# A change to a kernel

A Trainium2 kernel in Tile. Each change is traced through the code before it is run; then its result is given, and at the end why.

## The inputs

From the reference program:

~~~python
D_MODEL = 1024
BATCH = 1
SEQ = 2048
DEPTH = 1
N_META = 16
GRID_W = 64
HEAD_DIM = 128
N_Q_HEADS = 4
N_KV_HEADS = 2
Q_GROUP = N_Q_HEADS // N_KV_HEADS
ATTN_W = N_Q_HEADS * HEAD_DIM
KV_W = N_KV_HEADS * HEAD_DIM
N_FOURIER_GROUPS = 4
FOURIER_GROUP_W = 128
FOURIER_W = N_FOURIER_GROUPS * FOURIER_GROUP_W
MIX_W = ATTN_W + FOURIER_W
IN_PROJ_W = ATTN_W + 2 * KV_W + FOURIER_W
D_FF = 4 * D_MODEL
Q_BLOCK = 128
ROPE_THETA = 10000.0
ROPE_AXIS_DIM = HEAD_DIM // 2
RMS_EPS = 1e-6
kernel_name = 'hymba_axial_gqa_fnet_encoder_block'
_drawn_inputs = setup_inputs
def setup_inputs(seed: int = 0) -> dict:
    key = jax.random.key(seed)
    ks = jax.random.split(key, 16)
    f32 = jnp.float32
    def gain(k, shape):
        return 1.0 + 0.02 * jax.random.normal(k, shape, f32)
    x = jax.random.normal(ks[0], (BATCH, SEQ, D_MODEL), f32)
    meta_tokens = jax.random.normal(ks[1], (N_META, D_MODEL), f32)
    g_mix = gain(ks[2], (DEPTH, D_MODEL))
    w_in = jax.random.normal(ks[3], (DEPTH, D_MODEL, IN_PROJ_W), f32) * D_MODEL ** -0.5
    g_q = gain(ks[4], (DEPTH, HEAD_DIM))
    g_k = gain(ks[5], (DEPTH, HEAD_DIM))
    w_fourier = jax.random.normal(ks[6], (DEPTH, N_FOURIER_GROUPS, FOURIER_GROUP_W, FOURIER_GROUP_W), f32) * FOURIER_GROUP_W ** -0.5
    g_attn_out = gain(ks[7], (DEPTH, ATTN_W))
    g_fourier_out = gain(ks[8], (DEPTH, FOURIER_W))
    w_out = jax.random.normal(ks[9], (DEPTH, MIX_W, D_MODEL), f32) * MIX_W ** -0.5
    g_mlp = gain(ks[10], (DEPTH, D_MODEL))
    w_up = jax.random.normal(ks[11], (DEPTH, D_MODEL, D_FF), f32) * D_MODEL ** -0.5
    w_down = jax.random.normal(ks[12], (DEPTH, D_FF, D_MODEL), f32) * D_FF ** -0.5
    g_final = gain(ks[13], (D_MODEL,))
    return {'x': x, 'meta_tokens': meta_tokens, 'g_mix': g_mix, 'w_in': w_in, 'g_q': g_q, 'g_k': g_k,
            'w_fourier': w_fourier, 'g_attn_out': g_attn_out, 'g_fourier_out': g_fourier_out, 'w_out': w_out,
            'g_mlp': g_mlp, 'w_up': w_up, 'w_down': w_down, 'g_final': g_final}
def setup_inputs(seed=0):
    import zlib
    import numpy as np
    out = dict(_drawn_inputs(seed))
    spreads = {}
    factors = {'g_q': 5.227,
     'g_k': 4.577,
     'g_attn_out': 5.432,
     'g_fourier_out': 5.578,
     'g_mlp': 3.862,
     'g_final': 2.742}
    for name, (base, spread) in spreads.items():
        noise = np.random.default_rng([zlib.crc32(name.encode()), seed]).standard_normal(out[name].shape)
        drawn = base * np.exp(spread * noise) if base else spread * noise
        out[name] = __import__('jax').numpy.asarray(drawn.astype(out[name].dtype))
    for name, factor in factors.items():
        out[name] = (out[name] * factor).astype(out[name].dtype)
    return out
~~~

## The kernel

This version passes the check below. Parts that the changes do not touch are left out, as marked.

~~~python
import math
from contextlib import ExitStack
import numpy as np
import concourse.bass as bass
import concourse.tile as tile
from concourse import mybir
from concourse._compat import with_exitstack
F32 = mybir.dt.float32
R32 = mybir.dt.float32r
AF = mybir.ActivationFunctionType
ALU = mybir.AluOpType
AX = mybir.AxisListType
PSUM = bass.MemoryType.PSUM
DRAM = bass.MemoryType.DRAM
P = 128
D = 1024
SEQ = 2048
META = 16
L = SEQ + META
GRID = 64
HD = 128
NQ = 4
NKV = 2
NG = 4
FF = 4096
KT = D // P
NT = SEQ // P
HALF = L // 2
QUART = HALF // 2
REM = 96
MR = 96
CH = QUART // 2
# ... lines 33 to 45 stand in the diff
    return ap.bitcast(F32)
class Split:
    def __init__(self, nc):
        self.nc = nc
    def __call__(self, hi, lo, src, scale=None):
        nc = self.nc
        if scale is None:
            nc.scalar.copy(hi, src)
            nc.vector.tensor_tensor(lo, src, f32v(hi), op=ALU.subtract)
        else:
            nc.scalar.activation(hi, src, AF.Copy, scale=scale)
            nc.vector.scalar_tensor_tensor(lo, src, scale, f32v(hi), op0=ALU.mult, op1=ALU.subtract)
def mm3(nc, out, a, b, first, last, chain=False):
    nc.tensor.matmul(out, a[0], b[0], start=first, stop=False, skip_group_check=chain)
    nc.tensor.matmul(out, a[0], b[1], start=False, stop=False, skip_group_check=chain)
    nc.tensor.matmul(out, a[1], b[0], start=False, stop=last, skip_group_check=chain)
def ins_of(x):
    return getattr(x, "ins", x)
def bc(ap, shape):
    return ap.broadcast_to(shape)
LINE = 256
SMALL = 64
EDGE = 24
class Lines:
    def __init__(self, pool, small):
        self.pool, self.small = pool, small
    def release(self):
        self.pool.release()
    def tile(self, shape, dt, **kw):
        size = 4 * math.prod(shape[1:])
        if size <= SMALL:
            return self.small.tile(list(shape), dt, **kw)
        if size % LINE == 0:
            return self.pool.tile(list(shape), dt, **kw)
        n = -(-size // LINE) * LINE // 4
        t = self.pool.tile([shape[0], n], dt, **kw)[:, :math.prod(shape[1:])]
        return t if len(shape) == 2 else t.rearrange("p (a b) -> p a b", a=shape[1])
class Small:
    def __init__(self, pool):
        self.pool, self.slots = pool, {}
    def tile(self, shape, dt, tag, bufs=1, **kw):
        size = max(self.slots.get(tag, (0, 0))[1], -(-4 * math.prod(shape[1:]) // 32) * 32)
        self.slots[tag] = (bufs, size)
        return self.pool.tile(shape, dt, tag=tag, bufs=bufs, **kw)
# ... lines 90 to 94 left out
def encoder_block(ctx: ExitStack, tc: tile.TileContext, x, meta, w_in, w_f,
                  w_out, w_up, w_down, g_fin, g_cols, g_rows, c_id, c_rope, c_dft, c_even, c_odd, c_rem, out):
    nc = tc.nc
    split = Split(nc)
# ... lines 99 to 101 left out
    small = Small(ctx.enter_context(tc.tile_pool(name="small", bufs=1)))
    const = Lines(ctx.enter_context(tc.tile_pool(name="const", bufs=1)), small)
    dram = ctx.enter_context(tc.tile_pool(name="dram", bufs=1, space=DRAM))
# ... lines 105 to 107 left out
    ey = Lines(ctx.enter_context(tc.tile_pool(name="ey", bufs=1)), small)
    UA = ey.tile([P, NG, 1040], F32, name="UA", tag="e0")
    EV = ey.tile([P, NG, 1040], F32, name="EV", tag="e1")
    mid = Lines(tc.alloc_tile_pool(name="mid", bufs=1), small)
    edge = ctx.enter_context(tc.tile_pool(name="edge", bufs=1, side="right"))
    edge.tile([P, EDGE], F32, name="edge")
    tp = Lines(tc.alloc_tile_pool(name="p1", bufs=2, side="right"), small)
    wqk = Lines(tc.alloc_tile_pool(name="wqk", bufs=1, side="right"), small)
    wu = Lines(tc.alloc_tile_pool(name="wu", bufs=1, side="right"), small)
    trp = tc.alloc_tile_pool(name="trp", bufs=4, space=PSUM)
    xs = {}
    def load_x(j):
        rows = META if j == "m" else P
# ... lines 121 to 126 left out
    cols = small.tile([P, 24], F32, name="cols", tag="cols")
    nc.sync.dma_start(cols, g_cols)
    ident = const.tile([P, P], F32, name="ident")
    nc.sync.dma_start(ident, c_id)
# ... lines 131 to 138 left out
    def rstd_of(pool, ss, n, width, tag, rows=P):
        ms = pool.tile([P, n], F32, name="ms_" + tag, tag="ms_" + tag, bufs=2 if pool is tp else 4)
        nc.vector.tensor_scalar(ms[:rows], ss, 1.0 / width, EPS, op0=ALU.mult, op1=ALU.add)
# ... lines 142 to 144 left out
    q_d = [dram.tile([P, 2, NQ, 256], F32, name=f"q_d{b}") for b in range(8)]
    k_d = dram.tile([P, NKV, 2, SEQ + MR], F32, name="k_d")
    v_d = dram.tile([P, NKV, 2, NT, P], F32, name="v_d")
    v_n = dram.tile([P, NKV, NT, P], F32, name="v_n")
    v_m = dram.tile([MR, NKV, P], F32, name="v_m")
    h_d = [dram.tile([P, D], F32, name=f"h_d{t}") for t in range(NT)]
    def tbank(name, shape=(P, 512)):
        return trp.tile(list(shape), F32, name=name, tag="tr")
    def t2k(name, shape, dt=R32):
# ... lines 154 to 160 left out
    def split_w(k, c0):
        pool, w = (wu, 512) if c0 == 1024 else (wqk, 1024)
        if (k, w) not in W:
            W[k, w] = [pool.tile([P, w], R32, name=f"w{h}{w}_{k}") for h in "hl"]
        c = slice(c0 % 1024, c0 % 1024 + 512)
        split(W[k, w][0][:, c], W[k, w][1][:, c], raws.pop((k, c0)), c_mix(k))
    hT = {}
    LAST = SEQ // 256 - 1
    def norm_x(j, a):
        rows = META if j == "m" else P
# ... lines 171 to 177 left out
        nc.vector.tensor_tensor(sm[:rows], ss[:rows, 0:1], ss[:rows, 1:2], op=ALU.add)
        rs = rstd_of(tp, sm[:rows], 1, D, "x", rows)
        nc.scalar.activation(t[:rows], t[:rows], AF.Copy, scale=rs[:rows])
    def prep(j):
        for a in range(2):
            norm_x(j, a)
        if j == LAST:
            norm_x("m", 0)
            pm = tbank("pt_m", (P, KT, META))
        hT[j] = []
        for kk in range(KT // 2):
            yield
            ps = tbank(f"pt_{j}_{kk}")
            for i in range(2):
                for a in range(2):
                    k = 2 * kk + i
                    nc.tensor.transpose(ps[:, i * 256 + a * P:i * 256 + (a + 1) * P],
                                        xs[j, a][:, k * P:(k + 1) * P], ident)
            hi, lo = (t2k(f"ht{e}_{j}_{kk}", [P, 2, 256 + (META if j == LAST else 0)]) for e in "hl")
            split(hi[:, :, :256], lo[:, :, :256], ps.rearrange("p (i n) -> p i n", i=2))
            if j == LAST:
                if kk == 0:
                    for k in range(KT):
                        nc.tensor.transpose(pm[:, k, :], xs["m", 0][:META, k * P:(k + 1) * P], ident[:META, :META])
                split(hi[:, :, 256:], lo[:, :, 256:], pm[:, 2 * kk:2 * kk + 2, :])
# ... lines 203 to 207 left out
    def h_op(j, k, sl):
        if j == "m":
            return tuple(h[:, k % 4, :] for h in hT["m"][k // 4])
        hi, lo = hT[j][k // 2]
        return hi[:, k % 2, sl], lo[:, k % 2, sl]
    def spread_m():
        shape = [P, 2, MR // META, META]
        hT["m"] = []
        for kq in range(KT // 4):
            tiles = [t2k(f"ht{e}_m_{kq}", [P, 4, MR]) for e in "hl"]
            for i in range(2):
                for t, src, eng in zip(tiles, hT[LAST][2 * kq + i], (nc.scalar.copy, nc.vector.tensor_copy)):
                    eng(t[:, 2 * i:2 * i + 2].rearrange("p k (r n) -> p k r n", n=META),
                        bc(f32v(src[:, :, 256:]).rearrange("p k (r n) -> p k r n", r=1), shape))
            hT["m"].append(tiles)
    def w_op(k, c0, c1):
        w = W[k, 512 if c0 >= 1024 else 1024]
        c = slice(c0 % 1024, c0 % 1024 + c1 - c0)
        return w[0][:, c], w[1][:, c]
    def proj_u(j):
        n = 256 + META if j == LAST else 256
        n0 = META + 256 * j
        for cp in range(0, NG, 2):
# ... lines 231 to 234 left out
            for c in range(2):
                cc = 1024 + (cp + c) * P
                o = pss[c][:, 0] if j == LAST else pss[0][:, c]
                for k in range(KT):
                    mm3(nc, o, w_op(k, cc, cc + P), h_op(j, k, slice(0, n)), k == 0, k == KT - 1)
                yield
            for c, ps in enumerate(pss):
                g = slice(cp + c, cp + c + 1) if j == LAST else slice(cp, cp + 2)
                if j < 4:
                    nc.scalar.copy(UA[:, g, n0:n0 + 256], ps)
                    if j == 3:
                        nc.vector.tensor_tensor(EV[:, g, 1025:1032], UA[:, g, 1025:1032],
                                                UA[:, g, 1033:1040][:, :, ::-1], op=ALU.add)
                        nc.vector.tensor_tensor(UA[:, g, 1025:1032], UA[:, g, 1025:1032],
                                                UA[:, g, 1033:1040][:, :, ::-1], op=ALU.subtract)
                        nc.vector.tensor_copy(EV[:, g, 1032:1033], UA[:, g, 1032:1033])
                else:
                    if j == LAST:
                        nc.vector.tensor_copy(UA[:, g, 0:META], ps[:, :, 256:])
                        nc.vector.tensor_copy(EV[:, g, 0:1], ps[:, :, 256:257])
                    m1 = L - n0
                    r = slice(m1 - 255, m1 + 1)
                    y = ps[:, :, 0:256][:, :, ::-1]
                    nc.vector.tensor_tensor(EV[:, g, r], UA[:, g, r], y, op=ALU.add)
                    nc.vector.tensor_tensor(UA[:, g, r], UA[:, g, r], y, op=ALU.subtract)
    def proj_qkv(j, chunks=("q", "kv"), outer=False):
        n_a = 1 if j == "m" else 2
        rows = MR if j == "m" else P
        got = {}
        todo = [(c, a) for c in chunks for a in range(n_a)]
        if outer:
            for c, a in todo:
                got[c, a] = bank(f"p{c}_{j}_{a}")
            for k in range(KT):
                for c, a in todo:
                    c0 = 0 if c == "q" else 512
                    mm3(nc, got[c, a][:rows], h_op(j, k, slice(a * P, a * P + rows)), w_op(k, c0, c0 + 512),
                        k == 0, k == KT - 1)
            yield got
        else:
            for a in range(n_a):
                for c in chunks:
                    ps = got[c, a] = bank(f"p{c}_{j}_{a}")
                    c0 = 0 if c == "q" else 512
                    for k in range(KT):
                        mm3(nc, ps[:rows], h_op(j, k, slice(a * P, a * P + rows)), w_op(k, c0, c0 + 512),
                            k == 0, k == KT - 1)
                    yield got
    def post(j, a, pq, pkv):
        m = j == "m"
        rows = MR if m else P
        t = NT if m else 2 * j + a
# ... lines 287 to 289 left out
        for i in range(2):
            nc.gpsimd.tensor_tensor(cg[:rows, i], cs[:rows], gqk[:rows, i], op=ALU.mult)
        ss = tp.tile([P, 6], F32, name=f"sq_{t}", tag="sqs", bufs=2)
        qn = tp.tile([P, 6, P], F32, name=f"qn_{t}", tag="qn")
        t1 = tp.tile([P, 6, P], F32, name=f"t1_{t}", tag="t1", bufs=1)
        h0 = 4 if m else 0
# ... lines 296 to 300 left out
        for a0, a1, i in parts:
            ps = (pq if i == 0 else pkv)[:rows, :(a1 - a0) * P]
            shape = [rows, a1 - a0, P]
            nc.vector.tensor_tensor(qn[:rows, a0:a1], ps.rearrange("p (h e) -> p h e", e=P),
                                    bc(rs[:rows, a0 - h0:a1 - h0].rearrange("p (h o) -> p h o", o=1), shape),
                                    op=ALU.mult)
            nc.vector.tensor_tensor(t1[:rows, a0:a1], qn[:rows, a0:a1], bc(cg[:rows, i, 0:1, :], shape), op=ALU.mult)
            t2 = tp.tile([P, 4, P], F32, name=f"t2_{t}_{i}", tag="t2", bufs=1)
            v5 = lambda ap: ap.rearrange("p h (a s e) -> p h a s e", a=2, s=2)
            nc.vector.tensor_tensor(v5(t2[:rows, :a1 - a0]), v5(qn[:rows, a0:a1])[:, :, :, ::-1, :],
                                    bc(v5(cg[:rows, i, 1:2, :]), [rows, a1 - a0, 2, 2, 32]), op=ALU.mult)
            nc.vector.tensor_tensor(qn[:rows, a0:a1], t1[:rows, a0:a1], t2[:rows, :a1 - a0], op=ALU.add)
        vt = t2k(f"vt_{t}", [P, 2, 2, P])
        vr = tp.tile([P, 2, P], F32, name=f"vr_{t}", tag="vr", bufs=1)
        nc.scalar.copy(vr[:rows], pkv[:rows, 256:].rearrange("p (g e) -> p g e", g=2))
        if m:
            vs, hi = f32v(vt[:, :, 0, :]), vt[:, :, 1, :]
            nc.vector.memset(vs[:rows], 0.0)
            nc.scalar.copy(hi[:rows], vr[:rows])
            for o in (0, 32):
                nc.vector.tensor_copy(vs[o:o + META], f32v(hi[o:o + META]))
            nc.vector.tensor_tensor(vs[64:64 + META], vr[64:64 + META], f32v(hi[64:64 + META]), op=ALU.subtract)
            nc.sync.dma_start(v_m, vs[:rows])
        else:
            split(vt[:, :, 0, :], vt[:, :, 1, :], vr)
            nc.sync.dma_start(v_n[:, :, t, :], vr)
            nc.sync.dma_start(v_d[:, :, :, t, :].rearrange("p g l e -> p (g l) e"),
                              f32v(vt.rearrange("p g l e -> p (g l) e")))
        for _ in range(4 if j == 0 else 1):
            yield
        if not m:
            ps = tbank(f"ptq_{t}")
            for h in range(4):
                nc.tensor.transpose(ps[:, h * P:(h + 1) * P], qn[:, h, :], ident)
            qt = tp.tile([P, 2, NQ, P], R32, name=f"qt_{t}", tag="qt", bufs=1)
            v = ps.rearrange("p (h n) -> p h n", h=4)
            split(qt[:, 0], qt[:, 1], v)
            nc.sync.dma_start(q_d[t // 2].rearrange("p l h n -> p (l h) n")[:, :, (t % 2) * P:(t % 2 + 1) * P],
                              f32v(qt.rearrange("p l h n -> p (l h) n")))
        yield
        ps = tbank(f"ptk_{t}")
        for g in range(NKV):
            nc.tensor.transpose(ps[:, g * P:g * P + rows], qn[:rows, 4 + g, :], ident[:rows, :rows])
        kt = t2k(f"kt_{t}", [P, NKV, 2, P])
        v = ps[:, :NKV * P].rearrange("p (g n) -> p g n", g=2)[:, :, :rows]
        split(kt[:, :, 0, :rows], kt[:, :, 1, :rows], v)
        nc.sync.dma_start(k_d.rearrange("p g l n -> p (g l) n")[:, :, t * P:t * P + rows],
                          f32v(kt.rearrange("p g l n -> p (g l) n")[:, :, :rows]))
# ... lines 349 to 377 left out
    def chan_dft():
        for i in range(2):
            ps = bank(f"pcw{i}")
            nc.tensor.matmul(ps, cs_t[:, i, :], wf.rearrange("p g d -> p (g d)"), start=True, stop=True)
            nc.scalar.copy(cw[i].rearrange("p g d -> p (g d)"), ps)
    pend = []
    def fold(src, g):
        t = tp.tile([P, D], F32, name=f"fold{g}", tag="x", bufs=3)[:, :QUART]
        low, high = src[:, g, 0:QUART], src[:, g, QUART + 1:HALF + 1][:, ::-1]
        nc.vector.tensor_tensor(t, low, high, op=ALU.add)
        nc.vector.tensor_tensor(high, low, high, op=ALU.subtract)
        nc.scalar.copy(low, t)
    def fold_even(src, g):
        n, a, z = (CH, 0, QUART) if src is EV else (CH - 1, QUART + 1, HALF - 1)
        t = tp.tile([P, D], F32, name=f"folde{g}", tag="x", bufs=3)[:, :2 * n].rearrange("p (g n) -> p g n", g=2)
        g = slice(g, g + 2)
        low, high = src[:, g, a:a + n], src[:, g, z - n + 1:z + 1][:, :, ::-1]
        nc.vector.tensor_tensor(t, low, high, op=ALU.add)
        nc.vector.tensor_tensor(high, low, high, op=ALU.subtract)
        nc.scalar.copy(low, t)
    for j in range(LAST + 1):
# ... lines 399 to 412 left out
        else:
# ... lines 414 to 425 left out
            for n, got in enumerate(proj_qkv(j)):
# ... lines 427 to 433 left out
        for _ in nxt:
# ... lines 435 to 443 left out
    app = tc.alloc_tile_pool(name="app", bufs=1, space=PSUM)
    ap = Lines(tc.alloc_tile_pool(name="ap", bufs=1, side="right", reuse_waits="tile"), small)
    fp = Lines(tc.alloc_tile_pool(name="fp", bufs=1, reuse_waits="tile"), small)
    ap2 = Lines(tc.alloc_tile_pool(name="ap2", bufs=1, side="right", reuse_waits="tile"), small)
    TW = 2 * CH
    last_acts = []
    ROWS = _rows()
    def transform(tr):
# ... lines 452 to 461 left out
        for nt in range(len(full) + 1):
            rows = P if nt < len(full) else REM
            if nt < n_tab or rows == REM:
                raw = fp.tile([P, TW], F32, name=f"traw{tr}_{nt}", tag="traw", bufs=3)
                nc.sync.dma_start(raw[:rows], (c_even[tr, nt] if tr < 2 else c_odd[tr - 2, nt]) if rows == P else c_rem[tr])
                raw = raw.rearrange("p (c n) -> p c n", c=2)
                hi = fp.tile([P, 2, CHP], R32, name=f"thi{tr}_{nt}", tag="thi", bufs=T_BUFS[1])[:, :, :CH]
                with ExitStack() as behind:
                    for i in last_acts:
                        behind.enter_context(tc.issue_after(i))
                    nc.scalar.copy(hi[:rows], raw[:rows])
                    if rows == P:
                        lo = fp.tile([P, 2, CHP], R32, name=f"tlo{tr}_{nt}", tag="tlo", bufs=T_BUFS[0])[:, :, :CH]
                        nc.vector.tensor_tensor(lo, raw, f32v(hi), op=ALU.subtract)
                        tabs.append((hi, lo))
                    else:
                        nc.vector.tensor_tensor(hi[32:64], raw[32:64], f32v(hi[32:64]), op=ALU.subtract)
# ... lines 479 to 484 left out
            hi = fp.tile([P, NG, P], R32, name=f"ahi{tr}_{nt}", tag="ahi", bufs=T_BUFS[1])
            cp = nc.scalar.copy(hi[:rows], ps[:rows])
            if rows == P:
                lo = fp.tile([P, NG, P], R32, name=f"alo{tr}_{nt}", tag="alo", bufs=T_BUFS[0])
                nc.vector.tensor_tensor(lo, ps, f32v(hi), op=ALU.subtract)
                acts.append((hi, lo))
            else:
                sb = nc.vector.tensor_tensor(hi[64:96], ps[64:96], f32v(hi[64:96]), op=ALU.subtract)
                acts.append(hi)
                last_acts[:] = [ins_of(cp), ins_of(sb)]
        def product(g, c):
            ps = bank(f"py{tr}_{g}_{c}", (P, CH))
            for q in range(n_tab):
                hi, lo = acts[q + c * n_tab if tr < 2 else q]
                mm3(nc, ps, (hi[:, g, :], lo[:, g, :]), (tabs[q][0][:, c], tabs[q][1][:, c]), q == 0, False)
# ... lines 500 to 512 left out
    def fourier():
        for par in range(2):
            pc = transform(2 * par)
            yield
            C = {}
            for g in range(NG):
                for c in range(2):
                    ps = pc(g, c)
                    C[g, c] = fp.pool.tile([P, CHP], F32, name=f"C{par}_{g}_{c}", tag="C", bufs=8)[:, :CH]
                    nc.scalar.copy(C[g, c], ps)
# ... lines 523 to 525 left out
            for g in range(NG):
                for c in range(2):
# ... lines 528 to 532 left out
                    nc.vector.tensor_tensor(t[:, g, col:col + n:step], C[g, c][:, m0:], ps[:, m0:], op=ALU.subtract)
# ... lines 534 to 536 left out
                    (t, col, _, n), = y_runs(par, e0, e1 + 1)
                    nc.vector.tensor_tensor(t[:, g, col:col + n:step][:, ::-1], C[g, c][:, :m1], ps[:, :m1], op=ALU.add)
                yield
    def misc(name, shape=(P, 512)):
        return app.tile(list(shape), F32, name=name, tag="misc")
    KVG = {}
    KC = 4 * P
    KCP = 640
    def load_k(b, g):
        kts = []
        for c in range(4):
            n = KC + (MR if c == 3 else 0)
            kt = ap.tile([P, 2, KCP if c == 3 else KC], R32, name=f"kt_{b}_{g}_{c}", tag=f"KT{c // 3}",
                         bufs=1 if c == 3 else 3)
            nc.gpsimd.dma_start(kt[:, :, :n], k_d[:, g, :, c * KC:c * KC + n])
            kts.append(kt)
        KVG["k"] = (g, kts)
    def load_v(b, g, native):
        vts = []
        for c in range(4):
            if native:
                vt = ap.tile([P, 4, P], F32, name=f"vn_{b}_{g}_{c}", tag="VT", bufs=4)
                nc.gpsimd.dma_start(vt, v_n[:, g, 4 * c:4 * c + 4])
            else:
                vt = ap.tile([P, 2, 4, P], R32, name=f"vt_{b}_{g}_{c}", tag="VT", bufs=4)
                nc.gpsimd.dma_start(vt, v_d[:, g, :, 4 * c:4 * c + 4])
            vts.append(vt)
        vt = ap.tile([P, P], R32, name=f"vm_{b}_{g}", tag="VM", bufs=1)
# ... lines 565 to 725 stand in the diff
            yield
        for t in range(NT):
            xt = op_.tile([P, D], F32, name=f"xo_{t}", tag="xo", bufs=2)
            nc.sync.dma_start(xt, x[t * P:(t + 1) * P, :])
            hi = op_.tile([P, NG, P], R32, name=f"yh_{t}", tag="yh", bufs=2)
            lo = op_.tile([P, NG, P], R32, name=f"yl_{t}", tag="yl", bufs=2)
            sq = op_.tile([P, NG, P], F32, name=f"ysq_{t}", tag="ysq", bufs=2)
            for par in range(2):
                for src, col, e, n in y_runs(par, 64 * t, 64 * t + 64):
                    y = src[:, :, col:col + n]
                    o = 2 * (e - 64 * t) + par
                    v = slice(o, o + 2 * n - 1, 2)
                    split(hi[:, :, v], lo[:, :, v], y)
                    nc.scalar.square(sq[:, :, v], y)
            ps = misc(f"pys_{t}", (P, 1))
            s1 = op_.tile([P, P], F32, name=f"ys1_{t}", tag="ys1", bufs=2)
            nc.vector.tensor_reduce(s1, sq.rearrange("p g n -> p n g"), axis=AX.X, op=ALU.add)
            nc.tensor.matmul(ps, s1, ones, start=True, stop=True)
            ss = op_.tile([P, 1], F32, name=f"yss_{t}", tag="yss", bufs=2)
            nc.vector.tensor_copy(ss, ps)
            rf = rstd_of(op_, ss, 1, 512, "f")
            for h in range(2):
                ps = bank(f"pof_{t}_{h}")
                for k in range(NG):
                    mm3(nc, ps, (hi[:, k, :], lo[:, k, :]), wt[k, h], k == 0, k == NG - 1)
                hs = slice(h * 512, (h + 1) * 512)
                nc.vector.scalar_tensor_tensor(xt[:, hs], ps, rf, xt[:, hs], op0=ALU.mult, op1=ALU.add)
                yield
            nc.sync.dma_start(h_d[t], xt)
    class Att:
        def __init__(self):
            self.gen = attention()
            self.n = 0
            self.cap = 1 << 30
        def upto(self, steps):
            while self.n < min(steps, self.cap):
                self.n += 1
                if next(self.gen, "end") == "end":
                    self.n = 1 << 30
    att = Att()
    def wtile(src, name, scale=None):
        raw = wp.tile([P, 512], F32, name="wr_" + name, tag="wr", bufs=3)
        nc.sync.dma_start(raw, src)
        hi = wp.tile([P, 512], R32, name="wh_" + name, tag="wh", bufs=4)
        lo = wp.tile([P, 512], R32, name="wl_" + name, tag="wl", bufs=4)
        split(hi, lo, raw, scale)
        return hi, lo
    need = [1 + UNIT * 4 * (b0 + n) for b0, n in BLOCKS]
    def mix(gen, n, a0, a1, skip=0):
        i = 0
        for _ in gen:
            i += 1
            att.upto(int(a0 + (a1 - a0) * min(1.0, max(0, i - skip) / (n - skip))))
        att.upto(a1)
# ... lines 780 to 789 stand in the diff
    def a_tile(name, dt=F32):
        return mp.tile([P, 512], dt, name=name, tag="a", bufs=A_BUFS)
    def out_a(b):
        b0, n = BLOCKS[b]
        T = 2 * n
        H[b] = hs = []
        for t in range(T):
            h = hp.tile([P, D], F32, name=f"h_{b}_{t}", tag=f"h{int(b == 1)}", bufs=4)
            nc.sync.dma_start(h, h_d[2 * b0 + t])
            hs.append(h)
        ps = misc(f"pas_{b}", (P, T))
        for t in range(T):
            nc.tensor.matmul(ps[:, t:t + 1], sqs[b0 + t // 2][:, (t % 2) * P:(t % 2 + 1) * P], ones,
                             start=True, stop=True)
        ss = mp.tile([P, 4], F32, name=f"ass_{b}", tag="ass", bufs=1)
        nc.vector.tensor_copy(ss[:, :T], ps)
        ra = rstd_of(mp, ss[:, :T], T, 512, "a")
        sums = [mp.tile([P, 2], F32, name=f"hss_{b}_{t}", tag="hss", bufs=8) for t in range(T)]
        for half in range(2):
            c = slice(half * 512, (half + 1) * 512)
# ... lines 810 to 818 stand in the diff
                nc.vector.scalar_tensor_tensor(hs[t][:, c], pss[t], ra[:, t:t + 1], hs[t][:, c],
                                               op0=ALU.mult, op1=ALU.add)
                nc.scalar.activation(a_tile(f"hj_{b}_{t}_{half}"), hs[t][:, c], AF.Square,
                                     accum_out=sums[t][:, half:half + 1])
        MT[b] = ms = []
        for t in range(T):
            sm = mp.tile([P, 1], F32, name=f"hsm_{b}_{t}", tag="hsm", bufs=2)
            nc.vector.tensor_tensor(sm, sums[t][:, 0:1], sums[t][:, 1:2], op=ALU.add)
            ms.append(rstd_of(mp, sm, 1, D, "m2" if b == 2 else "m"))
            if b > 1:
                nc.sync.dma_start(h_d[2 * b0 + t], hs[t])
        att.cap = need[b + 1] + LEAD if b < 3 else 1 << 30
    def transposes(b):
        b0, n = BLOCKS[b]
        T = 2 * n
        mhl = [ey.tile([P, KT, 512], R32, name=f"mT{e}_{b}", tag=f"e{e}") for e in range(2)]
        ms = MT[b]
        MT[b] = [(mhl[0][:, k, :T * P], mhl[1][:, k, :T * P]) for k in range(KT)]
        for kk in range(KT // 2):
            m = [a_tile(f"m_{b}_{i}_{kk}").rearrange("p (t e) -> p t e", t=2) for i in range(n)]
            for t in range(T):
                nc.scalar.activation(m[t // 2][:, t % 2], H[b][t][:, kk * 256:(kk + 1) * 256], AF.Copy, scale=ms[t])
            for i in range(2):
                k = 2 * kk + i
                ps = app.tile([P, 512], F32, name=f"pmt_{b}_{k}", tag="S", bufs=2)
                for t in range(T):
                    nc.tensor.transpose(ps[:, t * P:(t + 1) * P], m[t // 2][:, t % 2, i * P:(i + 1) * P], ident)
                split(mhl[0][:, k, :T * P], mhl[1][:, k, :T * P], ps[:, :T * P], c_mlp(k))
            yield
    def up(b, grp):
        N = 256 * BLOCKS[b][1]
# ... lines 850 to 852 left out
        for k in range(KT):
            w = wtile(w_up[k * P:(k + 1) * P, f0:f0 + 512], f"up_{b}_{grp}_{k}")
            ws.append(w)
            if k < KT - 2:
                for f in range(4):
                    fs = slice(f * P, (f + 1) * P)
                    mm3(nc, pss[f][:, :N], (w[0][:, fs], w[1][:, fs]), MT[b][k], k == 0, False)
                yield
        for f in range(4):
            fs = slice(f * P, (f + 1) * P)
            for k in (KT - 2, KT - 1):
                mm3(nc, pss[f][:, :N], (ws[k][0][:, fs], ws[k][1][:, fs]), MT[b][k], False, k == KT - 1)
# ... lines 865 to 867 left out
        for f in range(4):
            r = a_tile(f"r_{b}_{grp}_{f}")[:, :N]
            nc.scalar.activation(r, pss[f][:, :N], AF.Relu)
            nc.scalar.square(r, r)
            hl = tuple(a_tile(f"a{e}_{b}_{grp}_{f}", R32)[:, :N] for e in "hl")
            split(*hl, r)
            acts.append(hl)
        MT[b, grp] = acts
    def down(b, grp, halves=(0, 1)):
        T = 2 * BLOCKS[b][1]
# ... lines 878 to 884 left out
        for half in halves:
            c = slice(half * 512, (half + 1) * 512)
            pss = [bank(f"pdn_{b}_{grp}_{half}_{t}") for t in range(T)]
            for f in range(4):
                w = wtile(w_down[f0 + f * P:f0 + (f + 1) * P, c], f"dn_{b}_{grp}_{half}_{f}")
                for t in range(T):
                    ts = slice(t * P, (t + 1) * P)
                    mm3(nc, pss[t], (acts[f][0][:, ts], acts[f][1][:, ts]), w, f == 0, f == 3)
                yield
            for t in range(T):
                nc.vector.tensor_tensor(H[b][t][:, c], H[b][t][:, c], pss[t], op=ALU.add)
                if last:
                    nc.scalar.activation(a_tile(f"fj_{b}_{t}_{half}"), H[b][t][:, c], AF.Square,
                                         accum_out=sums[t][:, half:half + 1])
# ... lines 899 to 903 left out
    def final(b, gfin=None):
        b0, n = BLOCKS[b]
        hs = H.pop(b)
        gfin = gfin or load_gfin(b)
        for t in range(2 * n):
            ss = MT[b, "f"][t]
            sm = mp.tile([P, 1], F32, name=f"fsm_{b}_{t}", tag="hsm", bufs=2)
            nc.vector.tensor_tensor(sm, ss[:, 0:1], ss[:, 1:2], op=ALU.add)
            rs = rstd_of(mp, sm, 1, D, "m2" if b == 2 else "m")
            r0 = (2 * b0 + t) * P
            for i in range(2):
                v = hs[t][:, i * 512:(i + 1) * 512]
                nc.vector.scalar_tensor_tensor(v, v, rs, gfin[i], op0=ALU.mult, op1=ALU.mult)
                nc.sync.dma_start(out[r0:r0 + P, i * 512:(i + 1) * 512], v)
    def head(b):
# ... lines 919 to 930 left out
        def ahead():
            if todo and att.n >= need[todo[0]] + 2:
                yield from out_a(todo.pop())
# ... lines 934 to 941 left out
    a0, a2 = need[0] + LEAD, need[3] + 1
    a1 = a0 + (a2 - a0) * n0 // (n0 + n1)
    att.cap = need[0] + LEAD
    mix(head(0), n0, a0, a1)
    mix(head(1), n1, a1, a2)
    drain(down(1, 6))
    drain(out_a(3))
    ap2.release()
    ap.release()
    app.release()
    yp = tc.alloc_tile_pool(name="yp", bufs=4, space=PSUM)
# ... lines 953 to 955 left out
    s_d = [dram.tile([P, 7, 4, 512], F32, name=f"s_d{g}") for g in range(4)]
    sp = Lines(tc.alloc_tile_pool(name="sp", bufs=1, side="right", reuse_waits="tile"), small)
    ra = Lines(tc.alloc_tile_pool(name="ra", bufs=1, side="right", reuse_waits="tile"), small)
    rb = Lines(tc.alloc_tile_pool(name="rb", bufs=1, side="right", reuse_waits="tile"), small)
    def up_weights():
        for g in range(8):
# ... lines 962 to 968 left out
            def form(name, src):
                hi, lo = (sp.tile([P, 4, 256], R32, name=f"wu{e}{name}_{g}", tag="wu" + e, bufs=4) for e in "hl")
                split(hi, lo, src)
# ... lines 972 to 976 left out
            nc.vector.tensor_tensor(s1, a21, a22, op=ALU.add)
            nc.vector.tensor_tensor(s2, s1, a11, op=ALU.subtract)
            yield form("6", s2)
            yield form("5", s1)
            nc.vector.tensor_tensor(a11, a11, a21, op=ALU.subtract)
            yield form("7", a11)
            nc.vector.tensor_tensor(s2, a12, s2, op=ALU.subtract)
            yield form("3", s2)
            yield form("4", a22)
    def flip(b, hs, raw):
        ms = MT[b]
        for t in range(4):
            nc.vector.tensor_scalar(hs[t], hs[t], ms[t], None, op0=ALU.mult)
        for k in range(KT):
            ps = ybank(f"pmt_{b}_{k}")
            for t in range(4):
                nc.tensor.transpose(ps[:, t * P:(t + 1) * P], hs[t][:, k * P:(k + 1) * P], ident)
            nc.scalar.activation(raw[k // 4][:, k % 4], ps, AF.Copy, scale=c_mlp(k))
# ... lines 995 to 1005 left out
    def b_form(name, tiles, src):
        BF[name] = tuple([t[:, i] for t in half for i in range(t.shape[1])] for half in tiles)
        k = 0
        for hi, lo in zip(*tiles):
            n = hi.shape[1]
            split(hi, lo, src[:, k:k + n])
            k += n
    def minus(dst, a, b):
        for c in (slice(0, 2), slice(2, 4)):
            nc.vector.tensor_tensor(dst[:, c], a[:, c], b[:, c], op=ALU.subtract)
    def in_ey(e):
        t = ey.tile([P, 2, 4, 512], R32, name=f"bf{e}", tag=f"e{e}").rearrange("p l k n -> p (l k) n")
        return [t[:, 0:2], t[:, 2:4]], [t[:, 4:6], t[:, 6:8]]
    def in_hp(e, name):
        t = [hp.tile([P, 2, 512], R32, name=f"bf{name}_{i}", tag=f"h{e}", bufs=4) for i in range(4)]
        return t[:2], t[2:]
    def in_wp(name):
        return tuple([wp.tile([P, 1, 512], R32, name=f"bf{e}{name}_{i}", tag="w" + e, bufs=4) for i in range(4)]
                     for e in "hl")
    def in_pool(pool, name):
        t = pool.tile([P, 8, 512], R32, name="bf" + name, tag="bf" + name)
        return [t[:, 0:2], t[:, 2:4]], [t[:, 4:6], t[:, 6:8]]
    def flips():
        yield from flip(2, h2, (b11, b21))
        yield from flip(3, H.pop(3), (b12, b22))
    fl = flips()
    for _ in up(1, 7):
# ... lines 1033 to 1045 left out
    sl = Lines(tc.alloc_tile_pool(name="sl", bufs=1, reuse_waits="tile"), small)
    final(1, load_gfin(1, [wp.tile([P, 512], F32, name=f"gfin_1_{i}", tag="wr", bufs=3) for i in range(2)]))
    minus(b12, b22, b12)
    b_form("7", in_hp(1, "7"), b12)
    b_form("3", in_pool(sl, "3"), b22)
    minus(b21, b21, b22t)
    rb.release()
    sl4 = Lines(tc.alloc_tile_pool(name="sl4", bufs=1, reuse_waits="tile"), small)
    b_form("4", in_pool(sl4, "4"), b21)
    ra.release()
    pc = Lines(tc.alloc_tile_pool(name="pc", bufs=1, side="right", reuse_waits="tile"), small)
    def c_tile(name):
        return pc.tile([P, 512], F32, name=name, tag="c", bufs=10)
    def relu2(dst, src):
        nc.scalar.activation(dst, src, AF.Relu)
        nc.scalar.square(dst, dst)
# ... lines 1062 to 1068 left out
    def first_down():
# ... lines 1070 to 1075 left out
        for h in range(2):
            for x, r in (("a", a), ("b", w)):
                tags = ("us1", "us2") if h and x == "b" else ("wuh", "wul")
                hi, lo = (sp.tile([P, 2, 512], R32, name=f"{x}{e}1_0_{h}", tag=t, bufs=4 if t in ("wuh", "wul") else 1)
                          for e, t in zip("hl", tags))
                split(hi, lo, r[:, 2 * h:2 * h + 2])
                FIRST.append((hi, lo))
                yield
    first = first_down()
    for g in range(8):
        X, Y, p1, u2, p5, C = ({} for _ in range(6))
        def keep(name, p, t):
            nc.sync.dma_start(s_d[g // 2][:, ORDER.index(name), 2 * (g % 2) + p], t)
        for name in ORDER:
            hi, lo = ready.pop(0)
            m = BF[name]
            for p in range(2):
                if name == "1":
                    X[p] = bank(f"ux_{g}_{p}")
                elif name in "25":
                    Y[p] = ybank(f"uy{name}_{g}_{p}")
                o = (Y if name in "253" else X)[p]
                ps = slice(p * P, (p + 1) * P)
                for k in range(4):
                    mm3(nc, o, (hi[:, k, ps], lo[:, k, ps]), (m[0][k], m[1][k]),
# ... lines 1101 to 1104 left out
            elif g == 7:
                next(first, None)
                if name == "7":
                    load_h(0)
            for p in range(2):
                nm = f"{g}_{p}"
                if name in "165":
                    d = p1 if name == "1" else u2 if name == "6" else p5
                    d[p] = (pc if p else wp).tile([P, 512], F32, name=f"p{name}_{nm}", tag="p" if p else "wr", bufs=3)
# ... lines 1114 to 1137 left out
    drain(first)
# ... lines 1139 to 1143 left out
    dn = Lines(tc.alloc_tile_pool(name="dn", bufs=1, reuse_waits="tile"), small)
    RING = {"a": (dn, 8)}
    def down_operands():
        for g in range(4):
            raw, S = {}, {}
# ... lines 1149 to 1228 left out
    WHERE = {"1": (0, 0), "2": (0, 0), "6": (0, 1), "5": (4, 1), "7": (4, 1), "3": (0, 1), "4": (4, 0)}
    def square(t, half):
        nc.scalar.activation(junks[t % 2], hs[t][:, halves[half]], AF.Square, accum_out=sums[t][:, half:half + 1])
# ... lines 1232 to 1239 left out
    for g in range(4):
        X, Y = {}, {}
        last = g == 3
        for name in ORDER:
            (a0, b0), (a1, b1) = (lambda f: ((f[0], f[1]), (f[2], f[3])))(ready.pop(0))
            o0, half = WHERE[name]
            end = last and name in "374"
            def products(t):
# ... lines 1248 to 1252 left out
                ts = slice(t * P, (t + 1) * P)
# ... lines 1254 to 1257 left out
            def add(t):
                h = hs[o0 + t][:, halves[half]]
                nc.vector.tensor_tensor(h, h, (Y if name in "253" else X)[t], op=ALU.add)
            if not (last and name == "4"):
                for t in range(4):
                    products(t)
                if "b" not in RING:
                    sp.release()
                    dr = Lines(tc.alloc_tile_pool(name="dr", bufs=1, side="right", reuse_waits="tile"), small)
# ... lines 1267 to 1290 left out
    rows = []
# ... lines 1292 to 1348 left out
    return np.eye(P, dtype=np.float32), rope, dft, np.stack(full[:2]), np.stack(full[2:]), np.stack(rem)
# ... lines 1350 to 1353 left out
    rows = [f(np.asarray(inputs[n])[0]) for n in ('g_q', 'g_k') for f in (lambda g: g, swap)]
# ... lines 1355 to 1372 left out
~~~

## The check

Each version is built for the chip and then run in the instruction-level simulator with its race detector on. The run must end, and the outputs must be finite and agree with the reference within bounds. A version can fail by a data race, a semaphore race, a deadlock, NaN or inf, wrong values, a read of memory that it has not written, or a refusal by the build. The simulator fills memory that was never written with NaN and refuses most reads of bytes that still belong to an earlier tile. Tile gives a tile its slot at its first write; tiles of one tag take their slots in the order in which the code first writes them, while other ready work may be reordered; a deadlock over slots is found when the kernel is built.

## Change 1, to the kernel above

~~~diff
--- before.py
+++ after.py
@@ -33,13 +33,14 @@
 CHP = 272
 EPS = 1e-6
 BLOCKS = [(0, 2), (2, 2), (4, 2), (6, 2)]
-NATIVE = 8
-UNIT = 10
+NATIVE = 4
+LAG = 2
+UNIT = 18 + LAG
 LEAD = 8
 FLEAD = 30
 SKIP = 5
 T_BUFS = (6, 7)
-S_BUFS = 8
+S_BUFS = 17
 A_BUFS = 11
 ISQ = 1.0 / math.sqrt(HD)
 def f32v(ap):
@@ -565,161 +566,134 @@
         nc.gpsimd.dma_start(vt[:MR], v_m[:, g])
         vts.append(vt)
         KVG["v"] = (g, native, vts)
-    attT = {}
+    o_d = [dram.tile([P, NQ, 512], F32, name=f"o_d{b}") for b in range(4)]
+    sqs = {}
     def attention():
-        units = [(b0 + qh, g, h) for i, (b0, n) in enumerate(BLOCKS)
-                 for g in ((0, 1) if i % 2 == 0 else (1, 0)) for h in range(2) for qh in range(n)]
+        units = [(b0 + qh, g) for i, (b0, n) in enumerate(BLOCKS)
+                 for g in ((0, 1) if i % 2 == 0 else (1, 0)) for qh in range(n)]
         state = {}
         def start(u):
-            b, g, h = units[u]
+            b, g = units[u]
             native = u < NATIVE
-            q = ap.tile([P, 2, 256], R32, name=f"q_{b}_{u}", tag="q", bufs=2)
-            nc.gpsimd.dma_start(q, q_d[b][:, :, 2 * g + h])
+            q = ap.tile([P, 2, 2, 256], R32, name=f"q_{u}", tag="q", bufs=1)
+            nc.gpsimd.dma_start(q, q_d[b][:, :, 2 * g:2 * g + 2])
             if KVG.get("k", (None,))[0] != g:
                 load_k(b, g)
             if KVG.get("v", (None, None))[:2] != (g, native):
                 load_v(b, g, native)
-            state[u] = dict(q=q, S=[], k=KVG["k"][1], v=KVG["v"][2], native=native)
+            q = q.rearrange("p l h n -> p l (h n)")
+            state[u] = dict(q=(q[:, 0], q[:, 1]), S=[], k=KVG["k"][1], v=KVG["v"][2], native=native)
         def scores(u, i):
             s = state[u]
-            kt = s["k"]
-            q = s["q"]
             nm = f"{u}_{i}"
-            n = 2 if i < 8 else 1
-            rows = P if i < 8 else MR
-            ps = app.tile([P, 2, 256], F32, name="s_" + nm, tag="S", bufs=2)
-            for e in range(n):
-                t = 2 * i + e
-                c = min(t // 4, 3)
-                k0 = t * P - c * KC
-                mm3(nc, ps[:rows, e], (kt[c][:, 0, k0:k0 + rows], kt[c][:, 1, k0:k0 + rows]), (q[:, 0], q[:, 1]),
-                    True, True)
-            if i < 8:
-                S = ap.tile([P, 2, 256], F32, name="S_" + nm, tag="S", bufs=S_BUFS)
-            else:
-                S = ap.tile([P, 1, 256], F32, name="S_" + nm, tag="Sm", bufs=2)
-            nc.scalar.copy(S[:rows, :n], ps[:rows, :n])
+            rows = P if i < NT else MR
+            c = min(i // 4, 3)
+            kt, k0 = s["k"][c], i * P - c * KC
+            ps = app.tile([P, 512], F32, name="s_" + nm, tag="S", bufs=2)
+            mm3(nc, ps[:rows], (kt[:, 0, k0:k0 + rows], kt[:, 1, k0:k0 + rows]), s["q"], True, True)
+            S = ap.tile([P, 512], F32, name="S_" + nm, tag="S", bufs=S_BUFS)
+            nc.scalar.copy(S[:rows], ps[:rows])
             s["S"].append(S)
             if i == 1:
-                M = s["M"] = ap.tile([P, 2, 256], F32, name=f"M_{u}", tag="M", bufs=1)
+                M = s["M"] = ap.tile([P, 512], F32, name=f"M_{u}", tag="M", bufs=1)
                 nc.vector.tensor_tensor(M, s["S"][0], S, op=ALU.max)
             elif i > 1:
                 M = s["M"]
-                nc.vector.tensor_tensor(M[:rows, :n], M[:rows, :n], S[:rows], op=ALU.max)
+                nc.vector.tensor_tensor(M[:rows], M[:rows], S[:rows], op=ALU.max)
+        def over_keys(x, name, op):
+            ps = misc("pm_" + name, (P, 4, P))
+            for a in range(4):
+                nc.tensor.transpose(ps[:, a], x[:, a * P:(a + 1) * P], ident)
+            r = ap2.tile([P, 4], F32, name="mx_" + name, tag="mx", bufs=2)
+            nc.vector.tensor_reduce(r, ps, axis=AX.X, op=op)
+            return r
         def rows_to_cols(vec, name):
-            ps = misc("pd_" + name, (P, 2, P))
-            for a in range(2):
+            ps = misc("pd_" + name, (P, 4, P))
+            for a in range(4):
                 nc.tensor.transpose(ps[:, a], bc(vec[:, a:a + 1], [P, P]), ident)
-            ps = ps.rearrange("p a e -> p (a e)")
-            return ps
+            return ps.rearrange("p a e -> p (a e)")
         def stats(u):
             s = state[u]
-            nm = f"{u}"
-            M = s["M"]
-            nc.vector.tensor_tensor(M[:, 0], M[:, 0], M[:, 1], op=ALU.max)
-            ps = misc("pm_" + nm, (P, 2, P))
-            for h in range(2):
-                nc.tensor.transpose(ps[:, h], M[:, 0, h * P:(h + 1) * P], ident)
-            mx = ap2.tile([P, 2], F32, name="mx_" + nm, tag="mx", bufs=2)
-            nc.vector.tensor_reduce(mx, ps, axis=AX.X, op=ALU.max)
-            pd = rows_to_cols(mx, "m" + nm)
-            mb = ap2.tile([P, 1, 256], F32, name="mb_" + nm, tag="mb", bufs=2)
-            nc.scalar.copy(mb[:, 0], pd)
-            s["mb"] = mb
-            s["acc"] = ap2.tile([P, 2, 256], F32, name="acc_" + nm, tag="acc", bufs=2)
-            s["O"] = None
+            pd = rows_to_cols(over_keys(s["M"], f"m{u}", ALU.max), f"m{u}")
+            mb = s["mb"] = ap2.tile([P, 512], F32, name=f"mb_{u}", tag="mb", bufs=1)
+            nc.scalar.copy(mb, pd)
         def softmax(u, i):
             s = state[u]
             nm = f"{u}_{i}"
-            n = 2 if i < 8 else 1
-            rows = P if i < 8 else MR
+            rows = P if i < NT else MR
             S = s["S"][i][:rows]
-            nc.vector.tensor_tensor(S, S, bc(s["mb"][:rows], [rows, n, 256]), op=ALU.subtract)
+            nc.vector.tensor_tensor(S, S, s["mb"][:rows], op=ALU.subtract)
+            if i == 0:
+                s["acc"] = ap2.tile([P, 512], F32, name=f"acc_{u}", tag="acc", bufs=2)
+                s["O"] = app.tile([P, 512], F32, name=f"o_{u}", tag="O")
             acc = s["acc"]
-            if i == 0:
-                s["O"] = app.tile([P, 256], F32, name=f"o_{u}", tag="O")
             p = acc if i == 0 and not s["native"] else S
             nc.scalar.activation(p, S, AF.Exp, scale=ISQ)
             vt = s["v"]
-            if i == 8:
-                hi = ap2.tile([P, 2, 256], R32, name="ph_" + nm, tag="ph", bufs=2)[:, 0]
-                nc.scalar.copy(hi[:MR], p[:, 0])
-                nc.vector.tensor_tensor(hi[32:64], p[32:64, 0], f32v(hi[32:64]), op=ALU.subtract)
-                nc.vector.tensor_tensor(acc[:META, 0], acc[:META, 0], p[:META, 0], op=ALU.add)
+            if i == NT:
+                hi = ap2.tile([P, 512], R32, name="ph_" + nm, tag="ph", bufs=2)
+                nc.scalar.copy(hi[:MR], p)
+                nc.vector.tensor_tensor(hi[32:64], p[32:64], f32v(hi[32:64]), op=ALU.subtract)
+                nc.vector.tensor_tensor(acc[:META], acc[:META], p[:META], op=ALU.add)
                 nc.tensor.matmul(s["O"], vt[4][:MR], hi[:MR], start=False, stop=True)
                 return
+            v = vt[i // 4]
             if s["native"]:
                 if i == 1:
                     nc.vector.tensor_tensor(acc, s["S"][0], p, op=ALU.add)
                 elif i > 1:
                     nc.vector.tensor_tensor(acc, acc, p, op=ALU.add)
-                for e in range(2):
-                    t = 2 * i + e
-                    nc.tensor.matmul(s["O"], vt[t // 4][:, t % 4], p[:, e], start=t == 0, stop=False)
+                nc.tensor.matmul(s["O"], v[:, i % 4], p, start=i == 0, stop=False)
                 return
-            hi = ap2.tile([P, 2, 256], R32, name="ph_" + nm, tag="ph", bufs=2)
-            lo = ap2.tile([P, 2, 256], R32, name="pl_" + nm, tag="pl", bufs=2)
+            hi = ap2.tile([P, 512], R32, name="ph_" + nm, tag="ph", bufs=2)
+            lo = ap2.tile([P, 512], R32, name="pl_" + nm, tag="pl", bufs=2)
             split(hi, lo, p)
             if i > 0:
                 nc.vector.tensor_tensor(acc, acc, p, op=ALU.add)
-            for e in range(2):
-                t = 2 * i + e
-                v = vt[t // 4]
-                mm3(nc, s["O"], (v[:, 0, t % 4], v[:, 1, t % 4]), (hi[:, e], lo[:, e]), t == 0, False)
+            mm3(nc, s["O"], (v[:, 0, i % 4], v[:, 1, i % 4]), (hi, lo), i == 0, False)
         def finish(u):
-            b, g, h = units[u]
-            head = 2 * g + h
+            b, g = units[u]
+            s = state.pop(u)
+            sl = over_keys(s["acc"], f"l{u}", ALU.add)
+            rl = ap2.tile([P, 4], F32, name=f"rl_{u}", tag="rl", bufs=2)
+            nc.vector.reciprocal(rl, sl)
+            O = ap2.tile([P, 512], F32, name=f"O_{u}", tag="Osb", bufs=2)
+            nc.scalar.copy(O, s["O"])
+            nc.vector.tensor_tensor(O, O, rows_to_cols(rl, f"l{u}"), op=ALU.mult)
+            c = slice(b % 2 * 256, b % 2 * 256 + 256)
+            nc.sync.dma_start(o_d[b // 2][:, 2 * g:2 * g + 2, c], O.rearrange("p (h n) -> p h n", h=2))
+            nc.scalar.square(O, O)
             first = b not in sqs
-            s = state.pop(u)
-            nm = f"{u}"
-            acc = s["acc"]
-            nc.vector.tensor_tensor(acc[:, 0], acc[:, 0], acc[:, 1], op=ALU.add)
-            ps = misc("pl_" + nm, (P, 2, P))
-            for a in range(2):
-                nc.tensor.transpose(ps[:, a], acc[:, 0, a * P:(a + 1) * P], ident)
-            sl = ap2.tile([P, 2], F32, name="sl_" + nm, tag="sl", bufs=2)
-            nc.vector.tensor_reduce(sl, ps, axis=AX.X, op=ALU.add)
-            rl = ap2.tile([P, 2], F32, name="rl_" + nm, tag="rl", bufs=2)
-            nc.vector.reciprocal(rl, sl)
-            O = ap2.tile([P, 256], F32, name="O_" + nm, tag="Osb", bufs=1)
-            nc.scalar.copy(O, s["O"])
-            pd = rows_to_cols(rl, "l" + nm)
-            hi, lo = attT[b, head] = tuple(ap2.tile([P, 256], R32, name=f"at{e}_{b}_{head}", tag="at" + e, bufs=8)
-                                           for e in "hl")
-            nc.vector.tensor_tensor(O, O, pd, op=ALU.mult)
-            split(hi, lo, O)
             if first:
                 sqs[b] = ap2.tile([P, 256], F32, name=f"sq_{b}", tag="sq", bufs=3)
-            sq = sqs[b]
-            if first:
-                nc.scalar.square(sq, O)
+                nc.vector.tensor_tensor(sqs[b], O[:, :256], O[:, 256:], op=ALU.add)
             else:
-                nc.scalar.square(O, O)
-                nc.vector.tensor_tensor(sq, sq, O, op=ALU.add)
+                for h in range(2):
+                    nc.vector.tensor_tensor(sqs[b], sqs[b], O[:, h * 256:(h + 1) * 256], op=ALU.add)
         start(0)
-        for i in range(9):
+        for i in range(NT + 1):
             scores(0, i)
         yield
         stats(0)
         for u in range(len(units)):
             nx = u + 1 < len(units)
-            if nx:
-                start(u + 1)
-            for i in range(9):
-                softmax(u, i)
+            for i in range(NT + 1 + LAG):
+                if i == 1 and nx:
+                    start(u + 1)
+                if i <= NT:
+                    softmax(u, i)
+                if nx and i >= LAG:
+                    scores(u + 1, i - LAG)
                 yield
-                if nx:
-                    scores(u + 1, i)
             if nx:
                 stats(u + 1)
             finish(u)
             yield
-    sqs = {}
     def out_f():
         wt = {}
         for k in range(NG):
             for h in range(2):
-                raw = wp.tile([P, 512], F32, name=f"wfr{k}_{h}", tag="wr", bufs=3)
+                raw = op_.tile([P, 512], F32, name=f"wfr{k}_{h}", tag="wr", bufs=3)
                 nc.sync.dma_start(raw, w_out[512 + k * P:512 + (k + 1) * P, h * 512:(h + 1) * 512])
                 wt[k, h] = tuple(op_.tile([P, 512], R32, name=f"wf{e}{k}_{h}") for e in "hl")
                 split(*wt[k, h], raw, c_fo(k))
@@ -780,10 +754,10 @@
     mix(fourier(), 20, 0, FLEAD, SKIP)
     fp.release()
     mid.release()
-    wp = Lines(tc.alloc_tile_pool(name="wp", bufs=1, reuse_waits="tile"), small)
     op_ = Lines(tc.alloc_tile_pool(name="op", bufs=1, reuse_waits="tile"), small)
     mix(out_f(), 36, FLEAD, need[0] + LEAD)
     op_.release()
+    wp = Lines(tc.alloc_tile_pool(name="wp", bufs=1, reuse_waits="tile"), small)
     hp = Lines(tc.alloc_tile_pool(name="hp", bufs=1, reuse_waits="tile"), small)
     mp = Lines(tc.alloc_tile_pool(name="mp", bufs=1, reuse_waits="tile"), small)
     H, MT = {}, {}
@@ -810,9 +784,9 @@
             pss = [bank(f"poa_{b}_{half}_{t}") for t in range(T)]
             for k in range(NQ):
                 w = wtile(w_out[k * P:(k + 1) * P, c], f"oa_{b}_{half}_{k}", c_ao(k))
+                a = wtile(o_d[b][:, k], f"at_{b}_{half}_{k}")
                 for t in range(T):
-                    ts = slice(t % 2 * P, (t % 2 + 1) * P)
-                    a = attT[b0 + t // 2, k]
+                    ts = slice(t * P, (t + 1) * P)
                     mm3(nc, pss[t], (a[0][:, ts], a[1][:, ts]), w, k == 0, k == NQ - 1)
                 yield
             for t in range(T):
~~~

### Trace

1. Hunks in order.
   - Constants: `NATIVE` 8→4, `LAG = 2`, `UNIT` 10→`18 + LAG` = 20, `S_BUFS` 8→17.
   - Attention: a unit becomes (b, g) with both heads side by side, 512 columns. `attT` is replaced by DRAM `o_d[0..3]`. `sqs` moves up. Touched SBUF tags: `q` (bufs 1), `S` (17), `M` (1), `mb` (1), `acc` (2), `ph`/`pl` (2), `Osb` (2), `sq` (3), `mx`, `rl`. Touched PSUM tags: `S` (2), `misc`, `O`. Tags `Sm`, `ath`, `atl` and `sl` go.
   - `out_f`: tag `wr` moves from `wp` to `op_`.
   - `wp` is allocated after `op_.release()`.
   - `out_a`: the operand is loaded from `o_d[b][:, k]` through `wtile`.

2. Native count. Units now run (0,0),(1,0),(0,1),(1,1),(2,1),(3,1),(2,0),(3,0),… Four native units cover block 0, as eight per-head units did. `load_v` runs at u = 0, 2, 4, 6, 10 and 14, where g or native changes. Closed.

3. Does the S ring hold? Unit u fills 17 slots. `scores(u + 1, j)` is traced in trip i = j + 2, after `softmax(u, j + 2)`. The last read of S[j] is in `softmax(u, j)`, or for S[0] at i = 1 (`s["S"][0]`). For j = 0 the slot is free after trip 1, and for j = 16 the write comes in trip 18, after trip 16. Closed by `if nx and i >= LAG`.

4. `q` with one slot: `start(u + 1)` is traced at i == 1, when every `scores(u, …)` is already traced (in unit u−1's trips 2 to 18). Old K tiles are likewise finished with. New V loads wait on softmax(u) up to i = 16, but on the gpsimd queue they come after q and K, which is all that scores(u+1) needs. No cycle there.

5. `M` and `mb` with one slot: M_{u+1} is first written at trip 3 of u, and its predecessor was last read in `stats(u)`. mb_{u+1} is written in `stats(u + 1)`, after all of softmax(u). `O` in PSUM: o_{u+1} starts after `nc.scalar.copy(O, s["O"])` in finish(u). Closed by code order.

6. Shapes. PSUM tiles `(P, 4, P)` and [P, 512] are 2 KiB, one bank, within the Trainium skill's PSUM page limit of 512 fp32 columns per matmul. `tensor_tensor(O, O, rows_to_cols(...))` has one PSUM input. Starts at partition 32 persist. `o_d[b // 2][:, 2 * g:2 * g + 2, c]` is written by four units per block, (b, g) over two each, and covers all of [P, 4, 512]. Layout matches `a[0][:, ts]`, t = 0..3. Legal.

7. Space. ap: q 4096, KT 12288 + 5120, VT 16384, VM 512, S 34816, M 2048 = 75264. ap2: mb 2048, acc/ph/pl/Osb 16384, sq 3072 = 21504. With wp 22528, hp 32768, the `a` ring 22528 and ey 33280, this is 207872, against about 208 KiB = 212992. At this stage `const` and `small` must fit in about 5,000 bytes. `ident` is 512 and the printed small tags are tens of bytes to 256 bytes each, but lines 131 to 138 are left out. The net growth is 16384 − 13312 = 3072 bytes. The sum of the printed tiles fits, though the total is not complete.

8. Step counts. Yields per unit: the loop `range(NT + 1 + LAG)` gives 19, plus one after `finish(u)`: 20 = `UNIT`. Is the number of units per b reflected elsewhere? The line `need = [1 + UNIT * 4 * (b0 + n) for b0, n in BLOCKS]` is in no hunk. Formerly 4 units per b × 10 = 40 steps. Now 2 units per b × 20 = 40 steps, yet the formula gives 80. So need = 161, 321, 481, 641, whereas block 0 is complete at step 1 + 20·4 = 81 and all attention ends at 321. Data is still written before it is read, so values are safe; the question is how far attention runs ahead.

9. Run-ahead before the first `out_a`. `self.cap = 1 << 30` at first. `mix(out_f(), 36, FLEAD, need[0] + LEAD)` ends with `att.upto(a1)`, a1 = 169. All of that is traced before `mix(head(0), …)`, hence before `out_a(0)`. Unit u ends at step 21 + 20u, so finish(7) ends at step 161 ≤ 169 and is traced.

10. Which tiles need `out_a` for their release? `sqs[b]`, tag "sq", bufs=3. Its first writes are: finish(0) → sqs[0], finish(1) → sqs[1], finish(4) → sqs[2], finish(5) → sqs[3]. The fourth needs sqs[0]'s slot. sqs[0] is read last by `nc.tensor.matmul(ps[:, t:t + 1], sqs[b0 + t // 2]…` in `out_a(0)`, traced after step 169. In the old version the cap was 81 + 8 = 89, within the first unit of block 1, so at most three were requested.

11. Could the builder schedule out_a(0)'s matmul ahead of the waiting sqs[3] write? Other ready work may be reordered, so follow what that matmul needs. It writes `misc(f"pas_{b}", (P, T))`. Pool `app` has bufs=1, so `misc` is one bank, first-written in code order. pas_0 must follow every misc tile of finish(5) to finish(7).

12. Do those misc tiles all drain without sqs[3]? finish(5)'s pm_l5 and pd_l5 are read before the sqs write, so they free. O_5 does not: `nc.vector.tensor_tensor(sqs[b], O[:, :256], O[:, 256:], op=ALU.add)` reads it and is blocked. Osb has two slots: O_6 takes the other. Unit 6, (2,0), accumulates into the existing sqs[2] and finishes. Unit 7's O_7 needs O_5's slot, so `nc.scalar.copy(O, s["O"])` blocks. Then pd_l7 cannot be read by `nc.vector.tensor_tensor(O, O, rows_to_cols(rl, f"l{u}"), op=ALU.mult)`, and the misc bank never frees.

13. The cycle: sqs[3] waits for sqs[0]'s release; that waits for out_a(0)'s matmul; that waits for pas_0's misc bank; that waits behind pd_l7; that waits for O_7; that waits for O_5's slot; that waits for the sqs[3] write. Every link is a data or slot dependency, so no priority choice breaks it. Late `pys_t` misc tiles of out_f queue behind the same bank.

14. Remaining places. `wp` moving after `op_` is safe by names: `out_f` uses only `op_.tile` for `wr`, and `wtile` is first called in head. `o_d` stores precede their loads in trace, so Tile orders them.

15. Weighing: the only open point besides the cycle is the space margin of step 7, where the printed tiles fit. The stale factor 4 in `need` lets attention request a fourth `sq` tile, and then a third `Osb` tile, before the only reader that can free the first. This holds on every schedule. The forecast is a slot deadlock, found when the kernel is built.

Verdict before the run: it deadlocks (chance of passing: 4 in 100).

### Result

The version deadlocked.

~~~text
DeadlockException: Deadlock detected!
Tile h_2_0_13508 (needed by I-13509, InstDMACopy from kernel.py::772) is waiting for a slot of tag 'h0' of pool 'hp' (bufs=4); all of that tag's slots are held by h_0_0_7506, h_0_1_7508, h_0_2_7510, h_0_3_7512.
Tile vt_6_0_0_10213 (needed by I-10214, InstDMACopy from kernel.py::563) is waiting for a slot of tag 'VT' of pool 'ap' (bufs=4); all of that tag's slots are held by vt_4_1_0_8019, vt_4_1_1_8021, vt_4_1_2_8023, vt_4_1_3_8025.
Tile vm_6_0_10221 (needed by I-10222, InstDMACopy from kernel.py::566) is waiting for a slot of tag 'VM' of pool 'ap' (bufs=1); all of that tag's slots are held by vm_4_1_8027.
Tile sq_5_8510 (needed by I-8511, InstTensorTensor from kernel.py::669) is waiting for a slot of tag 'sq' of pool 'ap2' (bufs=3); all of that tag's slots are held by sq_2_5964, sq_3_6420, sq_4_7996.
Tile O_12_10168 (needed by I-10169, InstTensorCopy from kernel.py::661) is waiting for a slot of tag 'Osb' of pool 'ap2' (bufs=2); all of that tag's slots are held by O_11_9624, O_9_8500.
Tile q_15_10791 (needed by I-10792, InstDMACopy from kernel.py::579) is waiting for a slot of tag 'q' of pool 'ap' (bufs=1); all of that tag's slots are held by q_14_10203.
Tile o_13_10194 (needed by I-10200, InstMatmult from kernel.py::60) is waiting for a slot of tag 'O' of pool 'app' (bufs=1); all of that tag's slots are held by o_12_9664.
Tile ph_13_2_10285 (needed by I-10287, InstTensorCopy from kernel.py::54) is waiting for a slot of tag 'ph' of pool 'ap2' (bufs=2); all of that tag's slots are held by ph_13_0_10196, ph_13_1_10225.
Tile S_14_2_10349 (needed by I-10350, InstTensorCopy from kernel.py::595) is waiting for a slot of tag 'S' of pool 'ap' (bufs=17); all of that tag's slots are held by S_13_10_9985, S_13_11_10020, S_13_12_10037, S_13_13_10072, S_13_14_10104, S_13_15_10111, S_13_16_10142, S_13_2_9769, S_13_3_9786, S_13_4_9821, S_13_5_9864, S_13_6_9881, S_13_7_9916, S_13_8_9933, S_13_9_9968, S_14_0_10297, S_14_1_10313.
[cut]
~~~

## Trying a fix

Step 8 found the fault: `need` keeps factor 4 though each b now has two units. With step 12's chain moved later, `sq_5` waits behind `sq_2`, `sq_3`, `sq_4`, while `O_9` and `O_11`, read by its sums, block `O_12`. Factor 2 restores the pacing; the message is cut.

~~~diff
--- before.py
+++ after.py
@@ -745,5 +745,5 @@
         split(hi, lo, raw, scale)
         return hi, lo
-    need = [1 + UNIT * 4 * (b0 + n) for b0, n in BLOCKS]
+    need = [1 + UNIT * 2 * (b0 + n) for b0, n in BLOCKS]
     def mix(gen, n, a0, a1, skip=0):
         i = 0
~~~

`need` becomes 81, 161, 241, 321, the values before the change. The cap of 89 stops before `finish(4)`, so only two `sq` tiles precede `out_a(0)`; each later cap asks for two more, after earlier readers are traced. No tile grows. The risk is a fault hidden until now: the space margin, the one-slot tags, or `o_d` values. The recounted orders and layouts hold, so a pass is likely. Chance of passing: 86 in 100.

The patched version passed the check.

The run confirms that pacing attention by two units per b clears the slot deadlock; the patched version was not run on a chip. The patch cures the fault for the check and adds no more order than the kernel had before the change. It keeps every hunk and gives up only the unintended run-ahead of attention. The one-slot tags and the `o_d` path passed only together with the rest.

## Why change 1 failed

The step count per b in `need`, which paces attention against `out_a`, should equal units per b times steps per unit. A larger count lets attention run ahead, which is safe only while its rings hold the extra tiles or the late-traced reader that frees them can still run. Before the change, four units of 10 steps made 40 per b, which the factor 4 matched. Change 1 makes two units of 20 steps, still 40, but the formula then counts 80.

Attention completes its blocks at steps 81, 161, 241 and 321. With the stale factor the gate `att.n >= need[todo[0]] + 2` stands at 323 for block 1, past the last attention step, so `out_a(1)`, the reader that frees `sqs[2]` and `sqs[3]`, is traced too late. It likely stands behind pd_l12 for the one `misc` bank, which the cut report does not show. With factor 2 the cap is 169 before `out_a(1)`, while finish(9), the first to ask for `sqs[5]`, comes at step 201.

On a chip. The build stops while the instructions are being ordered, so no program exists and nothing reaches a chip.

The trace in hindsight. Step 8 decided it: the stale factor in `need`. The cycle built on it is in the wrong block. Step 12's "O_7 needs O_5's slot" is false: O_6 finishes into the existing `sqs[2]` and frees its slot, so O_7 takes that one and pd_l7 is read. Step 13's "no priority choice breaks it" falls with it: sq_3 and sq_4 both got slots, so `out_a(0)` had released sq_0 and sq_1. The same pattern closes at block 2 instead. Step 15's order of requests is true in code order, and a slot deadlock did follow. Its "This holds on every schedule" is false for block 1, where `out_a(0)` can run and free the slot. Step 7's space doubt rested partly on left-out lines; the patched version's pass settles it.

To carry over. When a change regroups work units, recompute every step formula that paces producer against consumer, and check which ring fills if the consumer is traced late. In following such a ring, give a new tile any freed slot of its tag, not the oldest.
